# A change to a kernel

A Trainium2 kernel in raw Bass. Each change is traced through the code before it is run; then its result is given, and at the end why.

## The inputs

From the reference program:

~~~python
D_MODEL = 1024
BATCH = 1
SEQ = 1024
DEPTH = 2
GRID_W = 64
CTX_LEN = 256
N_EVEN = (DEPTH + 1) // 2
N_ODD = DEPTH // 2
RET_HEADS = 4
RET_DK = 128
RET_DV = 128
RET_CHUNK = 128
CONV_CH = D_MODEL // 2
CONV_WIDTH = 31
MLA_HEADS = 8
MLA_Q_LORA = D_MODEL // 2
MLA_KV_LORA = D_MODEL // 4
MLA_NOPE = 128
MLA_ROPE = 64
MLA_V = 128
MLA_QK = MLA_NOPE + MLA_ROPE
ATTN_BLOCK = 128
N_EXPERTS = 16
EC_CAPACITY_FACTOR = 2
EXPERT_FF = 1024
ROPE_BASE = 10000.0
EPS = 1e-6
A_QK = RET_HEADS * RET_DK
A_V = RET_HEADS * RET_DV
EVEN_SPLIT = (A_QK, 2 * A_QK, 2 * A_QK + A_V, 2 * A_QK + 2 * A_V, 2 * A_QK + 3 * A_V, 2 * A_QK + 3 * A_V + CONV_CH)
EVEN_IN = 2 * A_QK + 3 * A_V + 2 * CONV_CH
EVEN_MIX = A_V + CONV_CH
ODD_SPLIT = (MLA_Q_LORA, MLA_Q_LORA + MLA_KV_LORA)
ODD_IN = MLA_Q_LORA + MLA_KV_LORA + MLA_ROPE
ODD_MIX = MLA_HEADS * MLA_V
kernel_name = "hybrid_retention_conv_mla_ecmoe_dit"
~~~

The reference program's inputs, by name, type and shape:

~~~text
x: float32 [1, 1024, 1024]
c: float32 [1, 1024]
ctx: float32 [1, 256, 1024]
c_ctx: float32 [1024]
mod_w: float32 [2, 1024, 6144]
mod_b: float32 [2, 6144]
norm1_g: float32 [2, 1024]
norm2_g: float32 [2, 1024]
ev_w_in: float32 [1, 1024, 3584]
ret_decay_f: float32 [1, 4]
ret_decay_b: float32 [1, 4]
ret_gn_g: float32 [1, 512]
conv_w: float32 [1, 31, 512]
conv_b: float32 [1, 512]
conv_ln_g: float32 [1, 512]
conv_ln_b: float32 [1, 512]
ev_w_out: float32 [1, 1024, 1024]
od_w_in: float32 [1, 1024, 832]
mla_q_a_g: float32 [1, 512]
mla_kv_a_g: float32 [1, 256]
mla_w_uq: float32 [1, 512, 1536]
mla_w_ukv: float32 [1, 256, 2048]
mla_qk_g_q: float32 [1, 192]
mla_qk_g_k: float32 [1, 192]
od_w_out: float32 [1, 1024, 1024]
router_w: float32 [2, 1024, 16]
moe_w_gate: float32 [2, 16, 1024, 1024]
moe_w_up: float32 [2, 16, 1024, 1024]
moe_w_down: float32 [2, 16, 1024, 1024]
~~~

## The kernel

This version passes the check below. Parts that the changes do not touch are left out, as marked.

~~~python
from contextlib import ExitStack
import concourse.bass as bass
from concourse import mybir
F32 = mybir.dt.float32
F32R = mybir.dt.float32r
U32 = mybir.dt.uint32
ALU = mybir.AluOpType
ACT = mybir.ActivationFunctionType
AX = mybir.AxisListType
P = 128
D = 1024
KD = D // P
SEQ = 1024
CTX = 256
XT = SEQ // P
CT = CTX // P
NT = XT + CT
TOK = SEQ + CTX
HALF = D // 2
BANK = 512
# ... lines 21 to 26 left out
TAPS = 31
# ... lines 28 to 34 left out
R_QT, R_KT, R_K, R_V, R_GF, R_GB, R_QX = range(7)
RECW = 8 * HALF
AH = 8
NOPE = 128
ROPE = 64
QKD = NOPE + ROPE
# ... lines 41 to 43 left out
NE = 16
# ... lines 45 to 49 left out
PIECE = KD * 512
# ... lines 51 to 56 left out
class Signals:
# ... lines 58 to 63 left out
    def pair(self, name):
# ... lines 65 to 80 left out
def rows(dram, t, n=P):
    return dram[bass.ds(t * P, n), :]
def settle(eng, g):
    eng.sem_inc(g.tick, 1)
def mod_row(mod_d, stream, layer, which):
    a = layer * NMOD + which * D
    return mod_d[stream, a:a + D].partition_broadcast(P)
class At:
    def __init__(self, i, b):
        self.i, self.b, self.t = i, b, 2 * i + b
    def plus(self, n):
        return At(self.i + (self.b + n) // 2, (self.b + n) % 2)
# ... lines 93 to 99 stand in the diff
        step(At(i, 1))
    if hi > lo:
        with eng.Fori(lo, hi) as i:
            step(At(i, 0))
            step(At(i, 1))
    for i in range(max(lo, hi), pairs):
        step(At(i, 0))
        step(At(i, 1))
def transpose_tile(nc, g, bank, src, blocks=range(KD)):
    for n, k in enumerate(blocks):
        last = nc.tensor.transpose(g.psum[:, bank + n // 4, (n % 4) * P:(n % 4 + 1) * P],
                                   src[:, k * P:(k + 1) * P], g.ident[:, :])
# ... lines 112 to 119 left out
def rope_steps(nc, pool, signal, base, out, src, cs, tmp, parts, seg):
# ... lines 121 to 123 left out
    sv = src.rearrange("p h (a s m) -> p h a s m", a=2, s=2)
    tv = tmp.rearrange("p h (a s m) -> p h a s m", a=2, s=2)
    pool.wait_ge(signal, base + 1)
    nc.gpsimd.tensor_tensor(out, src, c, ALU.mult).then_inc(signal, 1)
# ... lines 128 to 152 left out
def is_ctx(s):
    return s % NT >= XT
# ... lines 155 to 158 left out
def front(nc, io, g, conv):
    with ExitStack() as st:
# ... lines 161 to 166 left out
        g0 = [arena[:, k * 4 * BANK:(k + 1) * 4 * BANK] for k in range(KD)]
# ... lines 168 to 170 left out
        whi, wlo = ([tile(f"{n}{b}", [P, 4, BANK], F32R) for b in range(3)] for n in ("whi", "wlo"))
        raw = [tile(f"raw{b}", [P, 4 * BANK]) for b in range(2)]
# ... lines 173 to 179 left out
        arow, brow = ([yf[:, (2 * m + n) * D:(2 * m + n + 1) * D] for m in range(2)] for n in range(2))
# ... lines 181 to 187 left out
        qx = [yf[:, 4 * D + d * HALF:4 * D + (d + 1) * HALF] for d in range(2)]
# ... lines 189 to 191 left out
        ssq, ms, rstd = ([tile(f"{n}{b}", [P, 1]) for b in range(2)] for n in ("ssq", "ms", "rstd"))
        g0_in = [sem(f"g0_in{k}") for k in range(KD)]
        raw_in, x_in, cs_in = sem.pair("raw_in"), sem.pair("x_in"), sem.pair("cs_in")
        qk_out, rp_out, turned_out = sem.pair("qk_out"), sem.pair("rp_out"), sem.pair("turned_out")
# ... lines 196 to 208 left out
        qx_set, qx_out = sem("qx_set"), sem("qx_out")
        conv_set = [sem(f"conv_set{j}") for j in range(4)]
        QUERY = range(2 * NT, 3 * NT)
# ... lines 212 to 223 left out
        def record(t):
            return [t + CT]
        with nc.Block() as block:
            @block.sync
            def _(sp):
                def load_x(t):
                    if t >= 2:
                        sp.wait_ge(scaled, t)
                    sp.dma_start(x[t % 2], rows(io["tok"], t)).then_inc(x_in[t % 2], 16)
# ... lines 233 to 235 left out
                def store_mod(n):
                    sp.wait_ge(row_set, n + 1)
                    for s in range(2):
                        dst = io["mod_d"][s, n * 4 * BANK:(n + 1) * 4 * BANK].rearrange("(q n) -> q n", q=4)
                        sp.dma_start(dst, row[s:P:32, :]).then_inc(mod_out, 16)
                def load_raw(i):
# ... lines 242 to 248 left out
                    if kind == "w":
                        src = rows(io["ev_w_in"], n // 2)[:, n % 2 * 4 * BANK:(n % 2 + 1) * 4 * BANK]
                    else:
                        src = rows(io["mod_w"], KD + n)
                    sp.dma_start(raw[i % 2][:, :], src).then_inc(raw_in[i % 2], 16)
                def load_cs(s):
# ... lines 255 to 257 left out
                    sp.dma_start(cs[s % 2], rows(io["rope_ret"], s % NT)).then_inc(cs_in[s % 2], 16)
                def store(src, part, s, done):
                    for r in record(s % NT):
                        sp.dma_start(rows(io["rec_d"], r)[:, part * HALF:(part + 1) * HALF], src).then_inc(done, 16)
# ... lines 262 to 265 left out
                for k in range(KD):
                    sp.dma_start(g0[k], rows(io["mod_w"], k)).then_inc(g0_in[k], 16)
# ... lines 268 to 278 left out
                sp.dma_start(brow[1], mod_row(io["mod_d"], 1, 0, SH1)).then_inc(rows_in, 16)
                sp.dma_start(taps[:, :], io["conv_w"]).then_inc(small_in, 16)
                sp.dma_start(tapb[:, :], io["conv_b"]).then_inc(small_in, 16)
                for s in range(f.STEPS + 3):
# ... lines 283 to 293 left out
                    if s - 2 in RP_STORES:
                        sp.wait_ge(rope, ropes(s - 2))
                        store(rp[s % 2], R_K, s - 2, rp_out[s % 2])
# ... lines 297 to 308 stand in the diff
                    if s + 1 in ROPED:
                        load_cs(s + 1)
                    if s >= 2 * NT - 2 and s % 8 == 2 and s <= f.MODS + NT:
# ... lines 312 to 320 left out
                sp.wait_ge(qx_out, 32 * NT)
            @block.gpsimd
            def _(pool):
# ... lines 324 to 331 left out
                for t in range(NT):
                    b = t % 2
                    pool.wait_ge(squared, t + 1)
                    if t >= 2:
                        pool.wait_ge(scaled, t)
# ... lines 337 to 342 stand in the diff
                    if k == 0 and n:
                        pe.wait_ge(row_set, n)
                    for q in range(4):
                        last = nc.tensor.matmul(g.psum[32 * q:32 * q + 32, 7, :], sc[:, k, :], w[:, q * BANK:(q + 1) * BANK],
# ... lines 347 to 384 left out
                def turn(s):
                    if s >= 2:
                        pe.wait_ge(turn_copied, s - 1)
                    if s < 2 * NT:
                        pe.wait_ge(u_set, s + 1)
                        src, blocks = u[s % 2], range(2)
                    elif is_ctx(s):
                        pe.wait_ge(evac, s - 2 * NT + 1)
                        src, blocks = qk[s % 2], range(4)
                    else:
                        pe.wait_ge(rope, ropes(s))
                        src, blocks = rp[s % 2], range(4)
                    transpose_tile(nc, g, 5 + s % 2, src, blocks).then_inc(turned, 1)
                pe.wait_ge(ones_set, 1)
                pe.wait_ge(gain_in, 16)
                for n in range(2):
                    last = nc.tensor.matmul(g.psum[:, n, :], ones, gain_row[:, n * BANK:(n + 1) * BANK], start=True, stop=True)
# ... lines 402 to 428 left out
            def _(act):
                def square(t):
                    act.wait_ge(x_in[t % 2], 16 * (t // 2 + 1))
# ... lines 432 to 449 left out
                def evacuate(s):
# ... lines 451 to 467 left out
                    dst, src = qk[s % 2], g.psum[:, bank(s), :]
                    if c == 3:
                        nc.scalar.activation(dst, src, ACT.Copy, scale=HD ** -0.5).then_inc(evac, 1)
                    elif c < 5:
                        nc.scalar.copy(dst, src).then_inc(evac, 1)
                    else:
                        nc.scalar.activation(dst, src, ACT.Silu).then_inc(evac, 1)
# ... lines 475 to 484 left out
                def copy_turned(s):
                    act.wait_ge(turned, s + 1)
                    if s < 2 * NT:
                        c, t = divmod(s, NT)
                        c0 = UC0 + P * (t - XT) if t >= XT else UX0 + P * t
                        nc.scalar.copy(conv.u[:, 2 * c:2 * c + 2, c0:c0 + P],
                                       g.psum[:, 5 + s % 2, 0:256].rearrange("p (j n) -> p j n", j=2)).then_inc(turn_copied, 1)
                    else:
                        if s - 2 in QK:
                            act.wait_ge(turned_out[s % 2], stored(QK, s - 2))
                        if s - 2 in QUERY:
                            act.wait_ge(qx_set, 2 * (s - 2 - 2 * NT) + 2)
# ... lines 497 to 507 left out
                for n in range(2):
                    act.wait_ge(spread, 3 + 2 * n)
                    nc.scalar.copy(brow[0][:, n * BANK:(n + 1) * BANK], g.psum[:, 4 + n, :]).then_inc(b_set, 1)
# ... lines 511 to 531 left out
            def _(dve):
                def first_half(n):
# ... lines 534 to 544 left out
                    nc.vector.tensor_tensor(h[0][:, c], h[0][:, c], brow[0][:, c], ALU.add).then_inc(h_set, 1)
# ... lines 546 to 552 left out
                def scale(t):
                    b, m = t % 2, int(t >= XT)
                    dve.wait_ge(rstd_set, 2 * t + 2)
                    if t == XT:
# ... lines 557 to 561 left out
                    nc.vector.scalar_tensor_tensor(h[b], x[b], rstd[b][:, 0:1], arow[m], ALU.mult, ALU.mult).then_inc(scaled, 1)
                    dve.wait_ge(scaled, t + 2)
                    nc.vector.tensor_tensor(h[b], h[b], brow[m], ALU.add).then_inc(h_set, 1)
# ... lines 565 to 586 left out
                def rotate(s):
# ... lines 588 to 595 left out
                    src, out, t3 = heads_view(qk[b]), heads_view(rp[b]), heads_view(tmp)
# ... lines 597 to 599 left out
                    sv = src.rearrange("p h (a s m) -> p h a s m", a=2, s=2)
# ... lines 601 to 607 left out
                    nc.vector.tensor_tensor(out, src, c, ALU.mult).then_inc(rope, 1)
                    dve.wait_ge(rope, base + 3)
                    nc.vector.tensor_tensor(out, out, t3, ALU.add).then_inc(rope, 1)
                def queries_scaled(s):
# ... lines 612 to 614 left out
                    if n:
                        dve.wait_ge(qx_out, 32 * n)
                    for d in range(2):
                        nc.vector.tensor_tensor(qx[d], turned_to[s % 2], xi[d], ALU.mult).then_inc(qx_set, 1)
                def convolve(n):
                    pair, n = divmod(n, 2 * TAPS)
# ... lines 621 to 626 stand in the diff
                        nc.vector.tensor_scalar(conv.y[:, j, :], us, w, tapb[:, j:j + 1], ALU.mult,
                                                ALU.add).then_inc(conv_set[j], 1)
                    else:
# ... lines 630 to 655 left out
                for s in range(f.STEPS + 1):
# ... lines 657 to 668 left out
                    if s - 2 in QUERY:
# ... lines 670 to 679 left out
def retention(nc, io, g, conv):
    with ExitStack() as st:
        tile = tiles_of(nc, st, "re")
        sem = Signals(nc, "re")
        dirs = range(2)
        TREC = 4 * HALF
        order = [[XT, XT + 1] + list(range(XT)), [XT + 1, XT] + list(reversed(range(XT)))]
# ... lines 687 to 691 left out
        total = [uf[:, t * HALF:(t + 1) * HALF] for t in range(NT)]
        gate = [[carve(HALF) for b in range(2)] for d in dirs]
        intra, xh, kz = ([carve(HALF) for d in dirs] for n in range(3))
        sm, qx = ([[carve(HALF) if n == 0 else tile(f"qx{d}{b}", [P, HALF]) for b in range(2)] for d in dirs]
                  for n in range(2))
        state = [[tile(f"state{d}{b}", [P, HALF]) for b in range(2)] for d in dirs]
        table = tile("table", [P, 6 * P + 2])
        lg, zeta, decay = conv.lg, conv.zeta, conv.decay
        stats = [tile(f"stats{d}", [P, HEADS, 6]) for d in dirs]
        mv = [tile(f"mv{d}", [P, HEADS, 2]) for d in dirs]
        ve, rs, nm = ([tile(f"{n}{d}", [P, HEADS]) for d in dirs] for n in ("ve", "rs", "nm"))
        ln = tile("ln", [P, 8])
        ys, yn = tile("ys", [P, HALF]), tile("yn", [P, HALF])
        mixc = [tile(f"mixc{b}", [P, HALF]) for b in range(2)]
        cst, cmv, cve, crs, cnm = (tile(n, [P, w]) for n, w in (("cst", 6), ("cmv", 2), ("cve", 1), ("crs", 1), ("cnm", 1)))
        table_in, ln_in, tables_made = (sem(n) for n in ("table_in", "ln_in", "tables_made"))
        qx_in = [sem.pair(f"qx_in{d}") for d in dirs]
        rec_in = [sem(f"rec_in{t}") for t in range(NT)]
        gate_in = [sem.pair(f"gate_in{d}") for d in dirs]
        scored, masked, kz_set, kv_sum, out_sum, state_set, stat, root, shift, normed, gated, added = (
            [sem(f"{n}{d}") for d in dirs] for n in (
                "scored", "masked", "kz_set", "kv_sum", "out_sum", "state_set", "stat", "root", "shift",
                "normed", "gated", "added"))
        total_out, mixc_out = sem("total_out"), sem.pair("mixc_out")
        c_cut, c_turned, c_stat, c_root, c_shift, c_normed, c_back, c_done = (
            sem("c_" + n) for n in ("cut", "turned", "stat", "root", "shift", "normed", "back", "done"))
        def second(i):
            return i == 1 or i >= 2 + XT // 2
# ... lines 720 to 723 left out
        with nc.Block() as block:
            @block.sync
            def _(sp):
                def load_rec(t):
                    sp.dma_start(rec[t], rows(io["rec_d"], t + CT)[:, 0:TREC]).then_inc(rec_in[t], 16)
                def load_gate(d, i):
                    if i >= 2:
                        sp.wait_ge(gated[d], i - 1)
                    c = (R_GF + d) * HALF
                    sp.dma_start(gate[d][i % 2], rows(io["rec_d"], order[d][i] + CT)[:, c:c + HALF]).then_inc(
                        gate_in[d][i % 2], 16)
                def load_qx(d, i):
                    if i >= 2:
                        sp.wait_ge(out_sum[d], i - 1)
                    c = (R_QX + d) * HALF
                    sp.dma_start(qx[d][i % 2][:, :], rows(io["rec_d"], order[d][i] + CT)[:, c:c + HALF]).then_inc(
                        qx_in[d][i % 2], 16)
# ... lines 741 to 743 left out
                load_rec(XT)
                sp.dma_start(table[:, :], io["ret_table"]).then_inc(table_in, 16)
                load_rec(XT + 1)
                for d in dirs:
                    load_qx(d, 0)
                sp.dma_start(ln[:, :], io["conv_ln"]).then_inc(ln_in, 16)
                for i in range(2):
                    for d in dirs:
                        load_gate(d, i)
                for d in dirs:
                    load_qx(d, 1)
                for i in range(2, 2 + XT // 2):
                    for d in dirs:
# ... lines 757 to 762 stand in the diff
                        for d in dirs:
                            sp.wait_ge(out_sum[d], 2)
                        load_wout(0)
                    if i == 7:
                        for d in dirs:
                            sp.wait_ge(out_sum[d], 7)
# ... lines 769 to 775 stand in the diff
                            t = order[d][i - 1]
                            sp.wait_ge(added[d], seconds(i - 1))
                            sp.dma_start(rows(io["mix_d"], t)[:, 0:HALF], total[t]).then_inc(total_out, 16)
                for d in dirs:
                    t = order[d][NT - 1]
                    sp.wait_ge(added[d], seconds(NT - 1))
                    sp.dma_start(rows(io["mix_d"], t)[:, 0:HALF], total[t]).then_inc(total_out, 16)
# ... lines 783 to 786 left out
            def _(pe):
                def scores(i, d):
# ... lines 789 to 792 left out
                    for h in range(HEADS):
                        last = nc.tensor.matmul(g.psum[:, d, h * P:(h + 1) * P], hs(r, h, R_KT * HALF),
                                                hs(r, h, R_QT * HALF), start=True, stop=True)
                    last.then_inc(scored[d], 1)
                def keys_values(i, d):
                    pe.wait_ge(kz_set[d], i + 1)
                    pe.wait_ge(state_set[d], i + 1)
                    for h in range(HEADS):
                        last = nc.tensor.matmul(g.psum[:, 2 + d, h * P:(h + 1) * P], hs(kz[d], h),
                                                hs(rec[order[d][i]], h, R_V * HALF), start=True, stop=True)
                    last.then_inc(kv_sum[d], 1)
                def outputs(i, d):
# ... lines 805 to 810 left out
                    for h in range(HEADS):
                        o = g.psum[:, 4 + d, h * P:(h + 1) * P]
                        nc.tensor.matmul(o, hs(sm[d][b], h), hs(rec[order[d][i]], h, R_V * HALF), start=True, stop=False)
                        last = nc.tensor.matmul(o, hs(qx[d][b], h), hs(state[d][b], h), start=False, stop=True)
                    last.then_inc(out_sum[d], 1)
                for d in dirs:
                    scores(0, d)
                for i in range(NT):
                    if i + 1 < NT:
                        for d in dirs:
# ... lines 821 to 825 left out
                    if i + 1 < NT:
                        for d in dirs:
                            keys_values(i, d)
                    for d in dirs:
# ... lines 830 to 835 left out
            def _(dve):
                for d in dirs:
                    nc.vector.memset(state[d][0][:, :], 0.0).then_inc(state_set[d], 1)
                dve.wait_ge(tables_made, 1)
                for d in dirs:
# ... lines 841 to 861 left out
                def moments(i, d):
                    dve.wait_ge(out_sum[d], i + 1)
                    if i:
                        dve.wait_ge(root[d], 2 * i - 1)
                        dve.wait_ge(shift[d], i)
# ... lines 867 to 871 left out
                def shifted(i, d):
# ... lines 873 to 875 left out
                    nc.vector.scalar_tensor_tensor(nm[d][:, :], mv[d][:, :, 0], -1.0, rs[d][:, :],
                                                   ALU.mult, ALU.mult).then_inc(shift[d], 1)
# ... lines 878 to 904 left out
                for d in dirs:
                    dve.wait_ge(shift[d], NT)
# ... lines 907 to 961 left out
            def _(act):
# ... lines 963 to 971 left out
                def cut(i):
                    if i:
                        act.wait_ge(c_turned, i)
                    c0 = P * i if i < XT else YC0 + P * (i - XT)
                    nc.scalar.copy(ys[:, :].rearrange("p (j n) -> p j n", j=4), conv.y[:, :, c0:c0 + P]).then_inc(c_cut, 1)
                def normalise(i, d):
                    act.wait_ge(shift[d], i + 1)
# ... lines 979 to 988 left out
                for i in range(NT):
# ... lines 990 to 1001 left out
                    for j in range(4):
                        c = slice(j * P, (j + 1) * P)
# ... lines 1004 to 1009 left out
def mixer_out(nc, io, g, layer):
    even = layer == 0
    nt = NT if even else XT
    streams = 2 if even else 1
    src = io["tok"] if even else io["x1_d"]
    res = io["x1_d"] if even else io["out"]
    with ExitStack() as st:
# ... lines 1017 to 1019 left out
        arow, brow, grow = ([carve(D) for s in range(streams)] for n in range(3))
        sq = carve(D)
        mix = [carve(D) for b in range(2)]
# ... lines 1023 to 1026 left out
        ret = [carve(HALF) for b in range(2)]
# ... lines 1028 to 1030 left out
        rstd = [tile(f"rstd{b}", [P, 1]) for b in range(2)]
        ex, aff, logit = tile("ex", [P, NE]), tile("aff", [P, NE]), tile("logit", [P, NE])
        shift = [tile(f"shift{s}", [P, NE]) for s in range(streams)]
        gain_in, a_made = sem("gain_in"), sem("a_made")
        x_in, mix_in, r_in = sem.pair("x_in"), sem.pair("mix_in"), sem.pair("r_in")
        x_out, h_out = sem.pair("x_out"), sem.pair("h_out")
# ... lines 1037 to 1048 left out
        logit_set, half_summed, end_sum = sem("logit_set"), sem("half_summed"), sem("end_sum")
# ... lines 1050 to 1054 left out
        w_pieces = [slice(n * WOUT // 4, (n + 1) * WOUT // 4) for n in range(4)]
        affT_clear = sem("affT_clear")
        ro = Routing(nc, io, g, layer, tile, sem)
        END = nt - 1
        def ends(a):
            return isinstance(a.i, int) and a.t == END
        def later(a, n=0):
# ... lines 1062 to 1067 stand in the diff
                if even:
                    sp.dma_start(gn[:, :], io["ret_gn_g"]).then_inc(gn_in, 16)
                for b in range(2):
                    sp.sem_inc(x_out[b], 16)
                    sp.sem_inc(h_out[b], 16)
                def load_mix(a):
                    b = a.b
                    if even:
# ... lines 1076 to 1104 stand in the diff
                    load_mix(At(0, b))
                for which, dst in ((G1, grow), (SC2, arow), (SH2, brow)):
                    for s in range(streams):
                        sp.dma_start(dst[s], mod_row(io["mod_d"], s, layer, which)).then_inc(gain_in, 16)
                    if which == G1:
                        for b in range(2):
# ... lines 1111 to 1117 stand in the diff
                    sp.wait_ge(h_out[b], 16 * (nt // 2 + 1))
                    settle(sp, g)
                sp.wait_ge(affT_set, nt)
# ... lines 1121 to 1123 left out
            def _(pe):
# ... lines 1125 to 1128 left out
                def turn_r(a):
                    pe.wait_ge(r_in[a.b], 16 * (a.i + 1))
                    if later(a):
                        pe.wait_ge(mix_set, a.t)
                    transpose_tile(nc, g, 0, ret[a.b], range(4)).then_inc(r_turned, 1)
                products = ((mix_high, wh), (mix_high, wl), (mix_low, wh))
                def output(a, c, ks):
                    for k in ks:
                        if a.t == 0 and c == 0 and k % 2 == 0:
                            pe.wait_ge(wl_set, k // 2 + 1)
                        for n, (x_part, w_part) in enumerate(products):
                            last = nc.tensor.matmul(g.psum[:, 1 + 2 * a.b + c, :], x_part[a.b][:, k * P:(k + 1) * P],
                                                    w_part[:, k, c * BANK:(c + 1) * BANK],
# ... lines 1142 to 1149 left out
                def route(p, n=None):
# ... lines 1151 to 1153 left out
                    if p.t == 0:
                        pe.wait_ge(shift_set, streams)
# ... lines 1156 to 1160 left out
                def turn_b(s):
                    pe.wait_ge(gain_in, 16 * (3 * streams + 1))
                    if s:
                        pe.wait_ge(bT_set, s)
                    transpose_tile(nc, g, 5, brow[s]).then_inc(b_turned, 1)
# ... lines 1166 to 1176 left out
                def step(a):
                    p, q = a.plus(-1), a.plus(-2)
# ... lines 1179 to 1186 left out
                    if a.t == 1 and streams == 2:
                        route_b(1)
                    if p.exists(nt):
                        turn_a(p)
                    if q.exists(nt):
                        turn_aff(q)
                    if even and a.plus(1).exists(nt):
                        turn_r(a.plus(1))
                    if a.t < END:
                        output(a, 1, range(KD)).then_inc(summed, 1)
                        if p.exists(nt):
# ... lines 1198 to 1211 left out
                    if a.t == 0:
                        route_b(0)
                        if streams == 2:
# ... lines 1215 to 1219 left out
                for t in range(nt):
# ... lines 1221 to 1223 left out
            def _(dve):
# ... lines 1225 to 1234 left out
                def low(a):
                    dve.wait_ge(high_set, a.t + 1)
                    nc.vector.tensor_tensor(mix_low[a.b][:, :], mix[a.b], mix_high[a.b][:, :].bitcast(F32),
# ... lines 1238 to 1243 left out
                dve.wait_ge(gain_in, 16 * (3 * streams + 1))
                for s in range(streams):
                    nc.vector.scalar_tensor_tensor(arow[s], arow[s], 1.0, sq, ALU.add, ALU.mult).then_inc(a_made, 1)
                dve.wait_ge(a_made, streams)
                def set_shift(s):
                    dve.wait_ge(b_routed, s + 1)
                    nc.vector.tensor_copy(shift[s][:, :], g.psum[:, 7, 0:NE]).then_inc(shift_set, 1)
                def logits(p):
                    dve.wait_ge(routed, p.t + 1)
                    dve.wait_ge(root, 2 * p.t + 2)
# ... lines 1254 to 1260 stand in the diff
                    dve.wait_ge(exp_set, p.t + 1)
                    nc.vector.reciprocal(rsm[:, :], esum[:, :]).then_inc(inv_set, 1)
                    dve.wait_ge(inv_set, p.t + 1)
                    if later(p):
                        dve.wait_ge(aff_turned, p.t)
                    nc.vector.tensor_scalar(aff[:, :], ex[:, :], rsm[:, 0:1], None, ALU.mult).then_inc(aff_set, 1)
# ... lines 1267 to 1276 stand in the diff
                        dve.wait_ge(x_set, n)
                        dve.wait_ge(x_in[b], 16 * (a.i + 1))
                        dve.wait_ge(h_out[b], 16 * (a.i + 1))
                    else:
                        dve.wait_ge(summed, a.t + 3)
                    nc.vector.tensor_tensor(y[:, w], g.psum[:, 1 + 2 * b + c, :], grow[s][:, w], ALU.mult).then_inc(y_set, 1)
                    dve.wait_ge(y_set, n + 1)
                    nc.vector.tensor_tensor(x[b][:, w], x[b][:, w], y[:, w], ALU.add).then_inc(x_set, 1)
# ... lines 1285 to 1291 stand in the diff
                        set_shift(a.t)
                    if p.exists(nt):
                        shifted(p)
# ... lines 1295 to 1306 left out
                    dve.wait_ge(x_in[b], 16 * (a.i + 1))
                    nc.vector.tensor_tensor(x[b], x[b], y, ALU.add).then_inc(x_set, 1)
                    if p.exists(nt):
                        logits(p)
                    dve.wait_ge(x_set, a.t + 1)
                    dve.wait_ge(h_out[b], 16 * (a.i + 1))
# ... lines 1313 to 1319 stand in the diff
                shifted(end)
                dve.wait_ge(affT_set, nt)
                ro.sort(dve)
            @block.gpsimd
            def _(pool):
                def step(a):
# ... lines 1326 to 1334 left out
                    if later(a, 1):
                        pool.wait_ge(h_set, a.t - 1)
                        settle(pool, g)
                        pool.wait_ge(logit_set, a.t - 1)
                    settle(pool, g)
                    nc.gpsimd.tensor_tensor(rstd[a.b][:, :], ms[:, :], g.mhalf[:, 0:1], ALU.pow).then_inc(root, 1)
                nc.gpsimd.memset(g.affT[:, :], -1.0).then_inc(affT_clear, 1)
                run(pool, step, nt // 2, 1, nt // 2 - 1)
                for b in range(2):
                    pool.wait_ge(h_out[b], 16 * (nt // 2 + 1))
# ... lines 1345 to 1347 left out
            def _(act):
# ... lines 1349 to 1359 left out
                def copy_r(a):
                    act.wait_ge(r_turned, a.t + 2)
                    act.wait_ge(split, a.t + 1)
                    nc.scalar.copy(mix[a.b][:, 0:HALF], g.psum[:, 0, :]).then_inc(mix_set, 1)
                def high(a):
                    act.wait_ge(mix_in[a.b], 16 * (a.i + 1))
# ... lines 1366 to 1368 left out
                    nc.scalar.copy(mix_high[a.b][:, :], mix[a.b]).then_inc(high_set, 1)
# ... lines 1370 to 1375 left out
                def copy_a(p, n=None):
                    c = slice(0, D) if n is None else slice(n * BANK, (n + 1) * BANK)
                    act.wait_ge(a_turned, p.t + 1 + (n or 0))
                    if p.t:
                        act.wait_ge(routed, p.t)
                    else:
                        act.wait_ge(b_routed, streams)
# ... lines 1383 to 1389 stand in the diff
                def exponents(p):
                    act.wait_ge(max_set, p.t + 1)
                    if later(p):
# ... lines 1393 to 1395 left out
                def square(a, n=None):
                    c = slice(0, D) if n is None else slice(n * BANK, (n + 1) * BANK)
# ... lines 1398 to 1402 left out
                def step(a):
                    p, q = a.plus(-1), a.plus(-2)
                    if p.exists(nt):
                        copy_a(p)
                    if q.exists(nt):
                        copy_aff(q)
                    if even and a.plus(1).exists(nt):
                        copy_r(a.plus(1))
                    if a.plus(1).exists(nt):
                        high(a.plus(1))
# ... lines 1413 to 1426 left out
                    if a.t == 0 and streams == 2:
                        copy_b(1)
                    if p.exists(nt):
# ... lines 1430 to 1437 left out
                act.wait_ge(a_made, streams)
                for t in range(nt):
                    step(At(t // 2, t % 2))
                act.wait_ge(affT_set, nt)
        sem.release()
def load_half(sp, io, g, expert, m):
    i, b = ORDER[m]
    c0, w = i * PIECE + b * PIECE // 2, PIECE // 2
    settle(sp, g)
    sp.dma_start(g.ring[:, c0:c0 + w], rows(io["moe_w"], expert * PIECES + i)[:, b * w:(b + 1) * w]
                 ).then_inc(g.half_in[m], 16)
def load_later(sp, io, g, part):
    w = KD * (QL + KVL + ROPE)
    if part == 0:
        for j in range(4):
            c = slice(j * w // 4, (j + 1) * w // 4)
# ... lines 1454 to 1460 left out
class Routing:
    def __init__(self, nc, io, g, layer, tile, sem):
        self.nc, self.io, self.g, self.layer, self.ctx = nc, io, g, layer, layer == 0
# ... lines 1464 to 1467 left out
        self.better, self.step = tile("better", [P, NE]), tile("step", [P, NE])
# ... lines 1469 to 1479 left out
        better, step, four = self.better, self.step, self.four
# ... lines 1481 to 1532 left out
    def tokens(self, pool):
        g, h_d = self.g, self.io["h_d"]
# ... lines 1535 to 1543 left out
def experts(nc, io, g, layer):
# ... lines 1545 to 1547 left out
    with ExitStack() as st:
# ... lines 1549 to 1575 left out
        with nc.Block(no_gpsimd_drain=True) as block:
            @block.sync
            def _(sp):
                sp.dma_start(grow[:, :], mod_row(io["mod_d"], 0, layer, G2)).then_inc(row_in, 16)
                if ctx:
                    a = layer * NMOD + G2 * D
                    src = io["mod_d"][1, a:a + D].rearrange("(q c) -> q c", q=4)
                    for q in range(4):
                        sp.dma_start(growc[32 * q:32 * q + 32, :], src[q].partition_broadcast(32)).then_inc(row_in, 16)
# ... lines 1585 to 1632 left out
            def _(pe):
# ... lines 1634 to 1645 left out
                def turn_h(e, q):
                    pe.wait_ge(h_set, 4 * e + 2 * q + 2)
                    for n in range(4):
                        c0 = (4 * q + n) * P
# ... lines 1650 to 1724 left out
            def _(act):
# ... lines 1726 to 1748 left out
                def silu_c(e):
# ... lines 1750 to 1752 left out
                    src = g.psum[:, 6, :].rearrange("p (j m n) -> p j m n", j=2, m=2)
                    nc.scalar.activation(silc[:, :, :], src[:, :, 0, :], ACT.Silu).then_inc(c_sil, 1)
# ... lines 1755 to 1788 left out
            def _(dve):
# ... lines 1790 to 1812 left out
                def gated_c(e):
# ... lines 1814 to 1816 left out
                    src = g.psum[:, 6, :].rearrange("p (j m n) -> p j m n", j=2, m=2)
                    nc.vector.tensor_tensor(hc[:, :, :], silc[:, :, :], src[:, :, 1, :], ALU.mult).then_inc(c_h, 1)
# ... lines 1819 to 1910 left out
        return max(s for s, step in enumerate(self.steps) if step[:2] == (kind, h)) + 1
def latent_attention(nc, io, g):
# ... lines 1913 to 1916 left out
    with ExitStack() as st:
# ... lines 1918 to 1935 left out
        arow, brow = ([g.ring[:, rows_at + (2 * s + m) * D:rows_at + (2 * s + m + 1) * D] for s in range(2)]
# ... lines 1937 to 1967 left out
        ssq, ms, rstd = ([tile(f"{n}{b}", [P, 1]) for b in range(2)] for n in ("ssq", "ms", "rstd"))
# ... lines 1969 to 1974 left out
        x_in = sem.pair("x_in")
# ... lines 1976 to 1983 left out
        uq_in = sem.pair("uq_in")
# ... lines 1985 to 1990 left out
        o_out = sem.pair("o_out")
# ... lines 1992 to 2013 left out
        with nc.Block() as block:
            @block.sync
            def _(sp):
                def load_x(p):
# ... lines 2018 to 2020 left out
                    sp.dma_start(x[p % 2], rows(io["x1_d"], order[p])).then_inc(x_in[p % 2], 16)
# ... lines 2022 to 2035 left out
                for dst, src in ((qa_row, io["q_a_g"].partition_broadcast(P)),
# ... lines 2037 to 2039 left out
                    sp.dma_start(dst, src).then_inc(small_in, 16)
# ... lines 2041 to 2049 left out
                for h in range(AH):
# ... lines 2051 to 2057 left out
                    if h == AH - 1:
                        sp.wait_ge(scored, XT * (AH - 1))
# ... lines 2060 to 2070 left out
            def _(pe):
# ... lines 2072 to 2097 left out
                def place(s):
                    before = s - 1 if bank(s) == bank(s - 1) else s - 2
                    if before >= 0:
                        pe.wait_ge(out_set, before + 1)
                    turn, make = hd.turn(s), hd.make(s)
                    if turn is not None:
                        pe.wait_ge(chain, hd.chained[turn])
                        for m, c0 in enumerate((first_col(turn), 512)):
                            last = nc.tensor.transpose(g.psum[:, bank(s), 256 + m * P:256 + (m + 1) * P],
                                                       taken[:, turn % 3, c0:c0 + P], g.ident[:, :])
                    if make is not None:
                        kind, h, t = hd.steps[make]
                        if h == 0:
                            pe.wait_ge(c_set, order.index(t) + 1)
                        if kind == "q":
                            pe.wait_ge(uq_in[h % 2], 16 * (h // 2 + 1))
                            for k in range(4):
                                last = nc.tensor.matmul(g.psum[:, bank(s), 64:256], cq[:, t, cols(k)], uq[h % 2][:, k, :],
                                                        start=(k == 0), stop=(k == 3))
                        else:
                            pe.wait_ge(kvl_set, h + 1)
                            for k in range(2):
                                for n, (a, w) in enumerate(((ckh, ukvh), (ckh, ukvl), (ckl, ukvh))):
                                    last = nc.tensor.matmul(g.psum[:, bank(s), 0:256], a[:, t, cols(k)], w[:, k, :],
                                                            start=(k == 0 and n == 0), stop=(k == 1 and n == 2))
                    last.then_inc(made, 1)
# ... lines 2124 to 2179 left out
                for slot in hd.SLOTS:
# ... lines 2181 to 2185 left out
                    for n, c in hd.pieces.get(slot, ()):
                        if c == 0:
                            if n % XT == 0:
                                pe.wait_ge(lo_set, hd.OF_HEAD * (n // XT + 1))
# ... lines 2190 to 2200 left out
            def _(act):
# ... lines 2202 to 2204 left out
                def square(p):
                    act.wait_ge(x_in[p % 2], 16 * (p // 2 + 1))
# ... lines 2207 to 2248 left out
                def place(s):
                    turn, make = hd.turn(s), hd.make(s)
                    act.wait_ge(out_set, s + 1)
                    if turn is not None:
                        kind, h, t = hd.steps[turn]
                        if kind == "k":
                            nc.scalar.copy(vh[h % 2][:, t, :], taken[:, turn % 3, P:2 * P])
                        dst = (qh if kind == "q" else kh)[h % 2]
                        nc.scalar.copy(dst[:, :, cols(t)], turned_to(turn)).then_inc(hi_set, 1)
                    if make is not None:
                        c0, width = first_col(make), QKD if hd.steps[make][0] == "q" else NOPE
                        b = make % 3
                        if make:
                            act.wait_ge(sq_set, make)
                        nc.scalar.activation(made_dump[:, 0:width], taken[:, b, c0:c0 + width], ACT.Square,
                                             accum_out=ss[:, b:b + 1]).then_inc(sq_set, 1)
# ... lines 2265 to 2337 left out
            def _(dve):
# ... lines 2339 to 2342 left out
                def scale(p):
                    b, s = p % 2, int(order[p] >= XT)
                    dve.wait_ge(x_in[b], 16 * (p // 2 + 1))
                    dve.wait_ge(rstd_set, 2 * p + 2)
                    nc.vector.scalar_tensor_tensor(x[b], x[b], rstd[b][:, 0:1], arow[s], ALU.mult, ALU.mult).then_inc(scaled, 1)
                    dve.wait_ge(scaled, p + 1)
                    nc.vector.tensor_tensor(x[b], x[b], brow[s], ALU.add).then_inc(h_set, 1)
# ... lines 2350 to 2471 left out
            def _(pool):
# ... lines 2473 to 2476 left out
                def root(p):
# ... lines 2478 to 2484 left out
                    nc.gpsimd.tensor_tensor(rstd[b][:, :], ms[b][:, :], g.mhalf[:, 0:1], ALU.pow).then_inc(rstd_set, 1)
# ... lines 2486 to 2494 left out
                def rope(signal, n, out, src, t):
                    sn = cs[:, t, ROPE:2 * ROPE].rearrange("p (a s m) -> p a s m", a=2, s=2)
                    sv, tv = (y.rearrange("p (a s m) -> p a s m", a=2, s=2) for y in (src, tb[:, :]))
                    nc.gpsimd.tensor_tensor(ta[:, :], src, cs[:, t, 0:ROPE], ALU.mult).then_inc(signal, 1)
# ... lines 2499 to 2600 left out
        self.y = st.enter_context(nc.sbuf_tensor("conv_y", [P, 4, YW], F32, side="right"))
# ... lines 2602 to 2686 left out
    arrays, io = {}, {}
    for name, value in lay_out(inputs, np).items():
        arrays["in_" + name] = np.ascontiguousarray(value)
        io[name] = nc.dram_tensor("in_" + name, value.shape, F32, kind="ExternalInput").ap()
    for name, shape in _SCRATCH.items():
        io[name] = nc.dram_tensor(name, shape, F32, kind="Internal").ap()
# ... lines 2693 to 2696 left out
~~~

## The check

Each version is built for the chip and then run in the instruction-level simulator with its race detector on. The run must end, and the outputs must be finite and agree with the reference within bounds. A version can fail by a data race, a semaphore race, a deadlock, NaN or inf, wrong values, a read of memory that it has not written, or a refusal by the build. The simulator fills memory that was never written with NaN and refuses most reads of bytes that still belong to an earlier tile.

## Change 1, to the kernel above

~~~diff
--- before.py
+++ after.py
@@ -93,7 +93,13 @@
     def exists(self, n):
         return not isinstance(self.i, int) or 0 <= self.t < n
     def stream(self):
-        return int(isinstance(self.i, int) and self.t >= XT)
+        return int(self.t < CT) if isinstance(self.i, int) else 0
+    def place(self, streams):
+        if streams == 1:
+            return self.t
+        if isinstance(self.i, int) and self.t < CT:
+            return XT + self.t
+        return self.t - CT
 def run(eng, step, pairs, lo, hi):
     for i in range(lo):
         step(At(i, 0))
@@ -297,12 +303,6 @@
                     if s - 2 in QK:
                         sp.wait_ge(turn_copied, s - 1)
                         store(turned_to[s % 2], R_QT if chunk(s - 2) == 2 else R_KT, s - 2, turned_out[s % 2])
-                    if s - 2 in QUERY:
-                        n = s - 2 - 2 * NT
-                        sp.wait_ge(qx_set, 2 * n + 2)
-                        for d in range(2):
-                            sp.dma_start(rows(io["rec_d"], n + CT)[:, (R_QX + d) * HALF:(R_QX + d + 1) * HALF],
-                                         qx[d]).then_inc(qx_out, 16)
                     if s == NT + 2:
                         sp.wait_ge(h_set, NT + 1)
                         sp.dma_start(powers, io["ret_table"][:, 4 * P:6 * P + 2]).then_inc(powers_in, 16)
@@ -337,6 +337,11 @@
                     nc.gpsimd.tensor_scalar(ms[b][:, :], ssq[b][:, :], 1.0 / D, EPS, ALU.mult, ALU.add).then_inc(rstd_set, 1)
                     pool.wait_ge(rstd_set, 2 * t + 1)
                     nc.gpsimd.tensor_tensor(rstd[b][:, :], ms[b][:, :], g.mhalf[:, 0:1], ALU.pow).then_inc(rstd_set, 1)
+                for t in range(NT):
+                    pool.wait_ge(qx_set, 2 * t + 2)
+                    for d in range(2):
+                        nc.gpsimd.dma_start(rows(io["rec_d"], t + CT)[:, (R_QX + d) * HALF:(R_QX + d + 1) * HALF],
+                                            qx[d]).then_inc(qx_out, 16)
             @block.tensor
             def _(pe):
                 def modulate(n, k, w, done):
@@ -621,6 +626,8 @@
                     tap, j = n // 2, 2 * pair + n % 2
                     if n == 0:
                         dve.wait_ge(turn_copied, NT * (pair + 1))
+                        if pair:
+                            dve.wait_ge(qx_out, 32 * NT)
                     w = taps[:, j * TAPS + tap:j * TAPS + tap + 1]
                     us = conv.u[:, j, tap:tap + YW]
                     if tap == 0:
@@ -757,6 +764,9 @@
                         load_rec(order[d][i])
                 sp.dma_start(g.router[:, :], io["router_w"][0]).then_inc(g.wout_in, 16)
                 for i in range(NT):
+                    for d in dirs:
+                        if i >= 1 and i + 1 < NT:
+                            load_qx(d, i + 1)
                     sp.wait_ge(c_done, i + 1)
                     sp.dma_start(rows(io["mix_d"], i)[:, HALF:D], mixc[i % 2][:, :]).then_inc(mixc_out[i % 2], 16)
                     if i == 2:
@@ -769,7 +779,6 @@
                         load_wout(1)
                     for d in dirs:
                         if i >= 1 and i + 1 < NT:
-                            load_qx(d, i + 1)
                             load_gate(d, i + 1)
                     if i and second(i - 1):
                         for d in dirs:
@@ -1062,6 +1071,10 @@
             return not (isinstance(a.i, int) and a.t <= n)
         def strip(t):
             return slice(32 * (t // 4), 32 * (t // 4) + NE)
+        def place(a):
+            return a.place(streams)
+        def stream(a):
+            return a.stream() if streams == 2 else 0
         with nc.Block(no_gpsimd_drain=True) as block:
             @block.sync
             def _(sp):
@@ -1076,29 +1089,29 @@
                         if later(a, 1):
                             sp.wait_ge(r_turned, a.t)
                             settle(sp, g)
-                        sp.dma_start(ret[b], rows(io["mix_d"], a.t)[:, 0:HALF]).then_inc(r_in[b], 16)
+                        sp.dma_start(ret[b], rows(io["mix_d"], place(a))[:, 0:HALF]).then_inc(r_in[b], 16)
                     sp.wait_ge(split, a.t + 1)
                     settle(sp, g)
                     if even:
-                        sp.dma_start(mix[b][:, HALF:D], rows(io["mix_d"], a.t)[:, HALF:D]).then_inc(mix_in[b], 16)
+                        sp.dma_start(mix[b][:, HALF:D], rows(io["mix_d"], place(a))[:, HALF:D]).then_inc(mix_in[b], 16)
                     else:
-                        sp.dma_start(mix[b], rows(io["mix_d"], a.t)).then_inc(mix_in[b], 16)
+                        sp.dma_start(mix[b], rows(io["mix_d"], place(a))).then_inc(mix_in[b], 16)
                 def load_x(a):
                     sp.wait_ge(x_out[a.b], 16 * (a.i + 1))
                     settle(sp, g)
                     if later(a, 1):
                         sp.wait_ge(scaled, a.t - 1)
                     settle(sp, g)
-                    sp.dma_start(x[a.b], rows(src, a.t)).then_inc(x_in[a.b], 16)
+                    sp.dma_start(x[a.b], rows(src, place(a))).then_inc(x_in[a.b], 16)
                 def step(a):
                     if a.plus(2).exists(nt):
                         load_mix(a.plus(2))
                     sp.wait_ge(x_set, a.t + 1 + int(ends(a)))
                     settle(sp, g)
-                    sp.dma_start(rows(res, a.t), x[a.b]).then_inc(x_out[a.b], 16)
+                    sp.dma_start(rows(res, place(a)), x[a.b]).then_inc(x_out[a.b], 16)
                     sp.wait_ge(h_set, a.t + 1)
                     settle(sp, g)
-                    sp.dma_start(rows(io["h_d"], a.t), h[a.b]).then_inc(h_out[a.b], 16)
+                    sp.dma_start(rows(io["h_d"], place(a)), h[a.b]).then_inc(h_out[a.b], 16)
                     if a.plus(2).exists(nt):
                         load_x(a.plus(2))
                 for b in range(2):
@@ -1111,7 +1124,7 @@
                             load_x(At(0, b))
                 sp.dma_start(sq, io["norm2_g"][layer].partition_broadcast(P)).then_inc(gain_in, 16)
                 ro.offsets(sp)
-                run(sp, step, nt // 2, 0, XT // 2 - 1)
+                run(sp, step, nt // 2, streams - 1, XT // 2 - 1)
                 for b in range(2):
                     sp.wait_ge(x_out[b], 16 * (nt // 2 + 1))
                     settle(sp, g)
@@ -1254,7 +1267,7 @@
                     if later(p):
                         dve.wait_ge(exp_set, p.t)
                     nc.vector.scalar_tensor_tensor(logit[:, :], g.psum[:, 7, 0:NE], rstd[p.b][:, 0:1],
-                                                   shift[p.stream()][:, :], ALU.mult, ALU.add).then_inc(logit_set, 1)
+                                                   shift[stream(p)][:, :], ALU.mult, ALU.add).then_inc(logit_set, 1)
                     dve.wait_ge(logit_set, p.t + 1)
                     nc.vector.tensor_reduce(nmax[:, :], logit[:, :], AX.X, ALU.max, negate=True).then_inc(max_set, 1)
                 def affinities(p):
@@ -1267,10 +1280,10 @@
                 def shifted(a):
                     dve.wait_ge(root, 2 * a.t + 2)
                     dve.wait_ge(a_turned, a.t + 1 + int(ends(a)))
-                    nc.vector.scalar_tensor_tensor(h[a.b], h[a.b], rstd[a.b][:, 0:1], brow[a.stream()], ALU.mult,
+                    nc.vector.scalar_tensor_tensor(h[a.b], h[a.b], rstd[a.b][:, 0:1], brow[stream(a)], ALU.mult,
                                                    ALU.add).then_inc(h_set, 1)
                 def half(a, c):
-                    b, s, w = a.b, a.stream(), slice(c * BANK, (c + 1) * BANK)
+                    b, s, w = a.b, stream(a), slice(c * BANK, (c + 1) * BANK)
                     n = a.t + c
                     if c == 0:
                         dve.wait_ge(half_summed, 1)
@@ -1285,7 +1298,7 @@
                     dve.wait_ge(x_set, n + 1)
                     nc.vector.tensor_tensor(h[b][:, w], x[b][:, w], arow[s][:, w], ALU.mult).then_inc(scaled, 1)
                 def step(a):
-                    b, s, p = a.b, a.stream(), a.plus(-1)
+                    b, s, p = a.b, stream(a), a.plus(-1)
                     if a.plus(1).exists(nt):
                         low(a.plus(1))
                     if isinstance(a.i, int) and a.t < streams:
@@ -1313,7 +1326,7 @@
                     nc.vector.tensor_tensor(h[b], x[b], arow[s], ALU.mult).then_inc(scaled, 1)
                     if p.exists(nt):
                         affinities(p)
-                run(dve, step, nt // 2, 1, nt // 2 - 1)
+                run(dve, step, nt // 2, streams, nt // 2 - 1)
                 end = At(END // 2, END % 2)
                 logits(end)
                 affinities(end)
@@ -1383,7 +1396,7 @@
                     nc.scalar.copy(aT[:, c], turned_bank[:, c]).then_inc(aT_set, 1)
                 def copy_aff(q):
                     act.wait_ge(aff_turned, q.t + 1)
-                    r, c0 = strip(q.t), P * (q.t % 4)
+                    r, c0 = strip(place(q)), P * (place(q) % 4)
                     if q.t == 0:
                         act.wait_ge(affT_clear, 1)
                     nc.scalar.copy(g.affT[r, c0:c0 + P], g.psum[0:NE, 7, P:2 * P]).then_inc(affT_set, 1)
~~~

### Trace

1. Hunks in order.
- `At.stream` now gives 1 for t < CT; the new `At.place` maps a step to a DRAM tile.
- `front`, sync: the `qx` stores to `rec_d` leave the SP loop.
- `front`, gpsimd: ten trips of `qx` stores are appended, counted on `qx_out`.
- `convolve`: a wait on `qx_out` at 32*NT is added when pair 1 begins.
- `retention`, sync: `load_qx(d, i + 1)` moves ahead of the `c_done` wait, and `load_gate` stays.
- `mixer_out`: the wrappers `place` and `stream` are added. Rows of `mix_d`, source, result and `h_d` go by place. SP's `lo` becomes streams-1 and DVE's becomes streams. `shift`, `brow`, `grow`, `arow` go by `stream`, and the `affT` strip goes by place.

2. Is the pool store ordered against both sides of `qx`? DVE writes `qx[d]` with `.then_inc(qx_set, 1)` twice per query tile. Pool runs `pool.wait_ge(qx_set, 2 * t + 2)`: 2 at t=0, 10 at t=4, 20 at t=9. Each trip adds 32 to `qx_out`. DVE holds `dve.wait_ge(qx_out, 32 * n)` before writing tile n, so for n=4 it needs 128, the full count of the first eight DMAs. DMAs of tile 4 cannot be issued before DVE has passed that wait and raised `qx_set` to 10, so no later DMA can fill the count. The Trainium skill warns that two DMAs sharing a semaphore can fill each other's counts; here every wait asks for the total of all DMAs issued so far, so the warning does not bite.

3. Can pool reach that loop? Its printed earlier loop waits on `squared` and `scaled` for NT tiles, all from the normalisation. The new loop is the last thing before `@block.tensor`, so nothing on pool stands behind it. Lines 324 to 331 are left out but precede both loops. The DMA is fp32 to fp32 from SBUF to DRAM, which gpsimd may issue. A Vector instruction in a 2-port mode can only delay its descriptors.

4. What did the removed SP block order for others? ACT's `act.wait_ge(qx_set, 2 * (s - 2 - 2 * NT) + 2)` guards `turned_to` against DVE's read and stays. The closing `sp.wait_ge(qx_out, 32 * NT)` stays too, so `rec_d` is complete before `retention` reads it.

5. Does the new `convolve` wait deadlock DVE? It asks for 320, which requires `queries_scaled` for all ten tiles, on the same engine. Queries run at s = 22 to 31. If the first op of pair 1 (n = 62) came before s = 31's query in DVE's program, DVE would wait on itself. The schedule of `convolve` in the loop is in left-out lines (657 to 679). The buffers still say something: `qx` lies at yf[4096:5120], with `yf` apparently the flat `conv.y` (its definition is left out). YW covers 1024 + 256 tokens and a gap, about 1300 columns, so 3*YW is about 3900 and `qx` falls inside j = 3. Were j = 3's tap 0 (n = 63) issued before the last query, the queries would overwrite the convolution, and the earlier version would be wrong. So n = 63 follows the last query, and n = 62 is the op directly before it. Only a query placed exactly between the two would hang. The work also fits: 124 ops spread over several dozen steps put n = 62 well past s = 31. No cycle is shown.

6. `load_qx` moved: at SP trip i it waits `out_sum[d] >= i`, meaning outputs(i-1) is done, then overwrites buffer (i+1)%2, which outputs(i-1) read. The data order is the same as before. Could waiting earlier close a cycle?
- Trip 1 needs out_sum 1. That is outputs(0), with qx 0, its records and gates preloaded.
- Trip 4 needs out_sum 4, i.e. step 3. qx(3) was loaded at trip 2, gate(3) at trip 2, and all records before the loop.
- Trip 7 needs out_sum 7: qx(6) and gate(6) came at trip 5, and qx(7) and gate(7) at trip 6. Trip 8 loads index 9.

The store delayed behind the wait is `mixc` tile i, whose buffer is needed again for tile i+2. Steps up to i-1 do not ask for that, and `mixc` i-1 was stored in the trip before. `load_gate(d, i+1)` still waits `gated` i after the load. It closes.

7. Loop bounds against symbolic `stream` and `place`. A symbolic step gets stream 0 and place t-2, so every symbolic t used must be at least 2.
- SP, layer 0: `run(sp, step, 5, 1, 3)`. Steps 0 and 1 are static, i = 1 and 2 symbolic (t = 2 to 5, places 0 to 3), and `a.plus(2)` gives t = 4 to 7, places 2 to 5. Static steps 6 to 9 have places 4 to 7. Steps 0 and 1 store rows 8 and 9.
- DVE, layer 0: `run(dve, step, 5, 2, 4)`. The first symbolic a is t = 4 and its p is t = 3, stream 0. With i = 1, p would have been t = 1, a context tile; `lo` = 2 avoids exactly that. Static steps 1 and 2 get p = 0 and 1 as ints, stream 1.
- Layer 1: streams = 1, so `place` returns t and `stream` returns 0, with bounds 0 and 1 as before.

8. Are rows mapped consistently? `front` treats t >= XT as context, and mixer places 8 and 9 are its steps 0 and 1 with stream 1. Loads of `mix_d`, `tok` and stores to `x1_d`, `h_d` all use `place`. `strip(place(q))` with place 8 gives partition 64, columns 0 to 127; step 2 gives partition 0. ACT's loop is static, so these are ints. `affT_clear` is still waited on at q.t == 0, the first write in time. `ro.sort` follows `affT_set >= nt`.

9. Is `shift[1]` ready when the first tile asks for it? Logits of p = 0 run in DVE step 1 and now read `shift[1]`, written by `set_shift(1)` in that same step. The skill says same-engine order does not make a Vector read-after-write safe. DVE executes `dve.wait_ge(routed, p.t + 1)`, and PE raises `routed` for p.t == 0 only after `pe.wait_ge(shift_set, streams)`, which is 2. `shift_set` = 2 is raised on completion of `set_shift(1)`, so the read is ordered. PE's `route_b(1)` sits in its step a.t == 1 near the top, as before.

10. `arow[1]`, `grow[1]`, `brow[1]` are now used first. `dve.wait_ge(gain_in, 16 * (3 * streams + 1))` covers all six rows and the norm row, and `dve.wait_ge(a_made, streams)` covers both `arow` updates. Both come before the loop. `END` is t = 9, stream 0, so `half` uses `grow[0]`, the latent gain for place 7.

11. Remaining callers: any `a.stream()` in left-out lines is not visible, and the printed uses are all converted. Counts of `x_out`, `h_out`, `r_in` go by step and not by place, so they are unchanged.

12. Weighing: no fault follows from the printed lines. The riskiest new access is DVE's first read of `shift[1]`, closed by `pe.wait_ge(shift_set, streams)` through `routed`. The residual doubt is the place of pair 1 in DVE's left-out schedule, where a hang would be the form. The forecast is a pass.

Verdict before the run: it passes the check (chance of passing: 87 in 100).

### Result

The version passed the check.

## Why change 1 passed

A near version failed with a data race:

~~~text
RaceCondition: Single-core race (core 0)
WRITE(conv_y) without proper synchronization with prior op READ(conv_y) that updates fr_qx_out to 304, but this WRITE only waited on fr_qx_out >= 288. The prior op is SDMA packets on SWDGE queue 0 (qPoolDynamic) engines 0,1,2,3,4,5,6,7,8,9,10,11,12,13,14,15 (#18 on engine 0).
Prior Instruction I-499 :  PL DMACopy wait:S[fr_qx_set]>=20 out=[dt.float32@rec_d_set+5770240:[[4096, 128], [1, 512]]] in=[dt.float32@conv_y_set+4096:[[5180, 128], [1, 512]]] queue=qPoolDynamic mode=Copy oob_is_err=True cce_op=AluOpType.bypass single_packet=False ant_dge_precooked=False  update:S[fr_qx_out]+=16
[cut]
~~~

From that version to this one:

~~~diff
--- before.py
+++ after.py
@@ -627,4 +627,6 @@
                     if n == 0:
                         dve.wait_ge(turn_copied, NT * (pair + 1))
+                        if pair:
+                            dve.wait_ge(qx_out, 32 * NT)
                     w = taps[:, j * TAPS + tap:j * TAPS + tap + 1]
                     us = conv.u[:, j, tap:tap + YW]
~~~

The easiest place to break is the reuse of `qx`. Its buffers are `yf[:, 4 * D + d * HALF:...]`. The message shows the DMA reading `conv_y_set+4096` with a row of 5180 elements, so YW is 1295 and j = 3 of `conv.y` covers 3885 to 5179, which contains both `qx` buffers (4096 to 5119). The convolution of pair 1 therefore writes over bytes that the last pool stores still read.

Before query tile n, DVE waits `dve.wait_ge(qx_out, 32 * n)`, so the last asks for 288. That covers tiles 0 to 8, not tile 9. The near version had nothing more: I-499, waiting `fr_qx_set` >= 20, is tile 9's d = 0 store and brings the count to 304, while the unnamed write had waited for 288. The write is likely the first op on j = 3.

This version adds `if pair:` and `dve.wait_ge(qx_out, 32 * NT)`, 320, the full count of all twenty DMAs, before pair 1 starts. The rule comes from the message and the DMA skill page: only the full increment shows that a DMA has finished. The simulator's pass says nothing of the chip. What ordered these accesses while SP issued the stores is not printed.

The trace in hindsight. The forecast was right. Step 5 came nearest: it placed `qx` inside j = 3 and used the fact to ask whether the new wait could hang. It did not say that the wait keeps the convolution off tile 9's stores still in flight, which is the race in the near version. Step 2 tested only the query writes against the stores, and step 12 named `shift[1]` as the riskiest access, so the central reason was reached in part. Step 5's schedule of `convolve`, the definition of `yf`, and the unseen callers in step 11 rested on left-out lines. The result settles the doubts about a hang in step 5 and about a cycle from the moved `load_qx` in step 6.

To carry over. When a store of a buffer moves to another DMA queue, find every later writer of the same bytes, including other views of the tensor, and check that it is ordered after the last store, as here by a wait for its full count; a wait made for the next reuse leaves the last one uncovered.
